# A change to a kernel

A Trainium2 kernel in raw Bass. Each change is traced through the code before it is run; then its result is given, and at the end why.

## The inputs

From the reference program:

~~~python
D_MODEL = 1024
BATCH = 1
SEQ = 256
DEPTH = 2
HEAD_DIM = 64
NSA_HEADS = 8
NSA_KV_HEADS = 2
NSA_GROUP = NSA_HEADS // NSA_KV_HEADS
MOBA_HEADS = 8
MIX_WIDTH = (NSA_HEADS + MOBA_HEADS) * HEAD_DIM
ROT_DIM = HEAD_DIM // 4
ROPE_THETA = 500000.0
CMP_LEN = 32
CMP_STRIDE = 16
CMP_HIDDEN = 256
SLC_BLOCK = 64
SLC_TOPN = 16
WINDOW = 512
MOBA_BLOCK = 256
MOBA_TOPK = 3
Q_BLOCK = 128
SLC_CHUNK = 128
MOBA_CHUNK = 32
D_FF = 2816
EPS = 1e-6
NEG = -1e30
FORCE_BONUS = 1e4
NSA_Q_COLS = NSA_HEADS * HEAD_DIM
NSA_KV_COLS = 3 * 2 * NSA_KV_HEADS * HEAD_DIM
NSA_GATE_COLS = NSA_HEADS * 3
MOBA_COLS = 3 * MOBA_HEADS * HEAD_DIM
IN_COLS = NSA_Q_COLS + NSA_KV_COLS + NSA_GATE_COLS + MOBA_COLS
RW_HEADS = 8
RW_HEAD_DIM = 64
RW_WIDTH = RW_HEADS * RW_HEAD_DIM
RW_DECAY_RANK = 64
RW_ICLR_RANK = 64
RW_GATE_RANK = 128
RW_COLS = 3 * RW_WIDTH + RW_DECAY_RANK + RW_ICLR_RANK + RW_GATE_RANK
RW_GN_EPS = 64e-5
RET_HEADS = 4
RET_QK_DIM = 64
RET_V_DIM = 128
RET_CHUNK = 128
def setup_inputs(seed=0):
    out = dict(first_inputs(seed))
    for name, value in second_inputs(seed + 1).items():
        if name != "x":
            out[name + "_2"] = value
    return out
def setup_inputs(seed=0):
    import zlib
    import numpy as np
    out = dict(_drawn_inputs(seed))
    spreads = {}
    factors = {'norm_ffn1': 3.579,
     'norm_mix': 4.318,
     'pos_ck': 8.0,
     'norm_ffn2': 4.128,
     'rw_w_up_2': 8.0,
     'rw_a0_2': 6.018,
     'rw_k_k_2': 4.867,
     'rw_k_a_2': 4.236,
     'rw_lnx_g_2': 5.402,
     'rw_lnx_b_2': 8.0,
     'sg_ln_g_2': 6.443,
     'sg_ln_b_2': 23.897,
     'ffn_conv_b_2': 4.942,
     'sg_b_2': 3.03}
    for name, (base, spread) in spreads.items():
        noise = np.random.default_rng([zlib.crc32(name.encode()), seed]).standard_normal(out[name].shape)
        drawn = base * np.exp(spread * noise) if base else spread * noise
        out[name] = __import__('jax').numpy.asarray(drawn.astype(out[name].dtype))
    for name, factor in factors.items():
        out[name] = (out[name] * factor).astype(out[name].dtype)
    return out
~~~

## The kernel

This version passes the check below. Parts that the changes do not touch are left out, as marked.

~~~python
from collections import Counter
from contextlib import ExitStack
import concourse.bass as bass
import numpy as np
from concourse import mybir
F32 = mybir.dt.float32
ALU = mybir.AluOpType
ACT = mybir.ActivationFunctionType
AX = mybir.AxisListType.X
P = 128
D = 1024
KT = D // P
S = 256
# ... lines 14 to 20 left out
GROUPS = 2
# ... lines 22 to 66 left out
def matmul3(pe, out, lhs, rhs, start, stop):
    pe.matmul(out, lhs[0], rhs[0], start=start, stop=False)
    pe.matmul(out, lhs[0], rhs[1], start=False, stop=False)
    return pe.matmul(out, lhs[1], rhs[0], start=False, stop=stop)
def matmul_halves(pe, out, lhs, rhs, **kind):
    for rows in (slice(0, DH), slice(DH, P)):
        last = pe.matmul(out[rows], lhs[:, rows], rhs, **kind)
# ... lines 74 to 81 left out
def norm_scalar(act, c, ph, t, before=None, between=None):
    s, n0 = ph.s, ph.n0
# ... lines 84 to 94 left out
    s, n0 = ph.s, ph.n0
# ... lines 96 to 119 left out
        last = pe.transpose(c.ps[banks[b]][:, (k - k0) * P:(k - k0 + 1) * P], c.h[:, t, k * P:(k + 1) * P], c.ident)
# ... lines 121 to 137 left out
def turned_high_scalar(act, c, banks, ph, high, of=BLOCKS):
    for b in of:
        act.wait_ge(ph.s["turned"], ph.n0["turned"] + b + 1)
        bank, out = turned_block(c, banks, high, b)
        act.activation(out, bank, ACT.Copy).then_inc(ph.s["hT_high"], 1)
def turned_low_vector(dve, c, banks, ph, high, low, of=BLOCKS):
    for b in of:
        dve.wait_ge(ph.s["hT_high"], ph.n0["hT_high"] + b + 1)
        bank, out = turned_block(c, banks, low, b)
        dve.tensor_tensor(out, bank, plain(turned_block(c, banks, high, b)[1]), ALU.subtract).then_inc(ph.s["hT_ready"], 1)
# ... lines 148 to 172 left out
class FfnMemory:
    def __init__(self, at, name, place):
        part = KT * FF_W
        def block(kind, col):
            return at(f"{name}_{kind}_{col}", col, [P, part], F32R if "split" in kind else F32)[:]
        self.hT = at(f"{name}_hT_split", place["hT"], [P, 2, KT, S], F32R)
        self.act = at(f"{name}_act_split", place["act"], [P, 2, 2, 2, S], F32R)
        self.arrived = [[block(f"arrived_gate_up{slot}", col) for col in cols] for slot, cols in enumerate(place["arrived"])]
        self.arrived_down = block("arrived_down", place["arrived_down"])
        self.parts = [[[block(f"split_gate_up{slot}", col) for col in cols] for cols in place["parts"][slot]] for slot in range(2)]
        self.down_parts = [[block("split_down", col) for col in cols] for cols in place["down_parts"]]
        if "taps" in place:
            self.taps = at(f"{name}_taps", place["taps"], [P, 2, CONV_W])
def blocks(first, *shape):
    width = KT * FF_W
    if not shape:
        return first
    step = width * int(np.prod(shape[1:]))
    return [blocks(first + n * step, *shape[1:]) for n in range(shape[0])]
def ffn_phase(nc, c, phase, mem, gain, weights, factor=0.5, conv=None, turn_banks=FIRST_BANKS, row_banks=(4, 5), same_as=None):
# ... lines 193 to 195 left out
    s, n0 = ph.s, ph.n0
    gu_loaded = (("gate0", "gate1"), ("up0", "up1"))
    hT_parts, act_parts = mem.hT, mem.act
# ... lines 199 to 202 left out
    hT = (hT_parts[:, 0], hT_parts[:, 1])
# ... lines 204 to 273 left out
    def scalar(act):
        def high_part(i, slot, n_loads, reuse, part):
# ... lines 276 to 278 left out
            act.activation(flat(w[part][slot][0]), arrived(part, slot), ACT.Copy).then_inc(s["gu_high"], 1)
# ... lines 280 to 282 left out
        def high_down(i, slot, reuse):
# ... lines 284 to 286 left out
            act.activation(flat(w[2][slot][0]), arrived(2, slot), ACT.Copy).then_inc(s["down_high"], 1)
        def high_first(part, h):
# ... lines 289 to 291 left out
            act.activation(w[part][0][0][:, ks], value, ACT.Copy).then_inc(s["up_high" if part else "gate_high"], 1)
        def copy_rows(t):
            act.wait_ge(s["rows_ready"], n0["rows_ready"] + t + 1)
            act.activation(c.h[:, t, 0:2 * S], c.ps[row_banks[t]][:], ACT.Copy).then_inc(s["rows_copied"], 1)
# ... lines 296 to 313 left out
        def step(i, slot, n_loads, reuse_down, first=False):
# ... lines 315 to 318 left out
            else:
                newest_tap(i - 2, slot, n_loads - 16)
                if not first:
                    high_down(i - 1, 1 - slot, reuse_down)
                silu_tapped(i - 2, slot)
                if first:
# ... lines 325 to 398 left out
    def vector(dve):
# ... lines 400 to 427 left out
        def step(i, slot, first=False):
# ... lines 429 to 432 left out
            else:
                older_taps(i - 2, slot)
                if not first:
                    low_down(i - 1, 1 - slot)
                product(i - 2, slot)
                if first:
# ... lines 439 to 481 left out
    def tensor(pe):
# ... lines 483 to 520 left out
        def hidden(i, slot, after_first=None):
            for f in range(2):
                bank = c.ps[2 * slot + f]
                for part in range(2):
# ... lines 525 to 528 left out
                    for k in range(KT):
                        last = matmul3(pe, bank[:, part * S:(part + 1) * S],
# ... lines 531 to 537 left out
        def down(i, slot, first=False):
            pe.wait_ge(s["down_split"], n0["down_split"] + i + 1)
            for f in range(2):
                pe.wait_ge(s["act_ready"], n0["act_ready"] + i * 2 + f + 1)
                for t in range(NT):
                    for half in range(2):
                        last = down_bank(slot, f, t, half, first and f == 0, False)
# ... lines 545 to 547 left out
        down(0, 0, first=True)
# ... lines 549 to 599 left out
class Ring:
    def __init__(self, ph, used, use_counts, arrived, parts):
        self.arrived, self.parts = arrived, parts
        self.s, self.n0, self.used, self.use_counts = ph.s, ph.n0, used, use_counts
    def load(self, sp, n, src):
# ... lines 605 to 607 left out
        sp.dma_start(self.arrived[n % RING][:, 0:width], src).then_inc(self.s[f"unit{n % RING}"], 16)
    def high(self, eng, n, width=UNIT, part=None):
        eng.wait_ge(self.s[f"unit{n % RING}"], self.n0[f"unit{n % RING}"] + 16 * (n // RING + 1))
        if n >= RING:
            eng.wait_ge(self.s[self.used], self.n0[self.used] + self.use_counts[n - RING])
        cols = slice(0, width) if part is None else slice(part * width // 4, (part + 1) * width // 4)
        eng.activation(self.parts[n % RING][0][:, cols], self.arrived[n % RING][:, cols], ACT.Copy
# ... lines 615 to 619 left out
        last = eng.tensor_tensor(self.parts[slot][1][:, cols], self.arrived[slot][:, cols],
                                 plain(self.parts[slot][0][:, cols]), ALU.subtract)
        if part in (None, 3):
            last.then_inc(self.s["unit_split"], 1)
    def operand(self, n, first, width):
        return tuple(self.parts[n % RING][lo][:, first:first + width] for lo in range(2))
RING_NAMES = " unit0 unit1 unit2 unit_high unit_split"
def both(parts, *index):
    return tuple(parts[(slice(None), lo, *index)] for lo in range(2))
FIRST_BASE = 45568
N_JOBS = 20
JOBS_FIRST = 10
N_WORK = 3 * NT * 4 * NH + 3 * NT * P + NT * NH
W_UNIT = KT * (2 * P + GATE_COLS)
def first_map(nc, c):
    def at(name, col, shape, dtype=F32):
        return nc.alloc_sbuf_tensor_at(name, shape, dtype, offset=FIRST_BASE + 4 * col)
    c.ffn = FfnMemory(at, "ffn", dict(hT=32, act=4128, arrived_down=6176, arrived=(blocks(9200, 2), blocks(23152, 2)),
                                      parts=(blocks(13296, 2, 2), blocks(27248, 2, 2)), down_parts=blocks(35440, 2, 2)))
    c.hT_parts = at("mixer_T_parts", 32, [P, 2, KT, S], F32R)
# ... lines 640 to 644 left out
    c.raw = at("raw", 12832, [P, N_TURNED, S])
# ... lines 646 to 651 left out
    c.units_arrived = [at(f"mixer_arrived{n}", col, [P, w]) for n, (col, w) in enumerate(zip((23152, 43632, 25200), widths))]
    c.units_parts = [[at(f"mixer_parts{n}_{lo}", col + lo * w, [P, w], F32R)[:] for lo in range(2)] for n, (col, w) in enumerate(zip((27248, 35440, 31344), widths))]
# ... lines 654 to 667 left out
CMP_T = N_ROT
N_TURNED = N_ROT + 4
W_IN = 2 * P + 4 * P + 2 * P + 2 * P + GATE_COLS + 3 * Q_COLS
WI_UNITS = [(n * 2 * P, 2 * P) for n in range(4)] + [(8 * P, 2 * P + GATE_COLS)]
WI_UNITS += [(10 * P + GATE_COLS + n * 2 * P, 2 * P) for n in range(6)]
def w_in_columns():
    def head(first, n):
        return list(range(first + n * DH, first + (n + 1) * DH))
# ... lines 676 to 693 left out
NSA_COUNTS = dict(gain_loaded=16, unit0=80, unit1=80, unit2=80, pos_loaded=32, wc1_loaded=32, wc2_loaded=64,
                  hid_turned=1, hid_copied=1, pad_ready=2, unit_high=60, copied=20, gelu_ready=1, exp_ready=48, pT_ready=48, cmp_exp=1,
# ... lines 696 to 702 left out
def nsa_phase(nc, c, gain, w_in, pos, w_c1, w_c2, w_out, same_as=None):
    ph = Phase(nc, "nsa",
                                "gain_loaded pos_loaded wc1_loaded wc2_loaded projected copied swapped sin_done rotated "
# ... lines 706 to 709 left out
    s, n0 = ph.s, ph.n0
# ... lines 711 to 713 left out
    jobs += [(5 + j // 2, j % 2 * P, "rotate", MQ_T + j) for j in range(8)]
    jobs += [(9 + half, 0, "values", 1 + half) for half in range(2)]
    N_IN = len(WI_UNITS)
    N_UNITS = N_IN + KT // 2
    assert len(jobs) == N_JOBS
    last_job = [max(i for i, job in enumerate(jobs) if job[0] == u) for u in range(N_IN)]
    ring = Ring(ph, "projected", [last + 1 for last in last_job] + [N_JOBS + 1], c.units_arrived, c.units_parts)
    rotated_jobs = [i for i, j in enumerate(jobs) if j[2] == "rotate"]
    at = 0
    def scratch(n):
        nonlocal at
        at += n
        return c.attention[:, at - n:at]
    units = attention_units()
    N_ATT = len(units)
    LAG = 3
    scores = [scratch(S) for _ in range(3)]
    BATCH = 4
    N_PLACES = 6
    probs = [scratch(S) for _ in range(4)] + [c.raw[:, n, :] for n in (KS_T, KW_T)]
    probsT = [scratch(S) for _ in range(3)] + [c.raw[:, CMP_T + n, :] for n in range(3)]
    low = scratch(NT * 4 * NH)
    total = scratch(NT * 4 * NH)
    weight = scratch(NT * 4 * NH)
    cs, cp, cpT = scratch(NT * P), scratch(NT * P), scratch(NT * P)
    c_low = scratch(NT * NH)
    parts = [c.branch_rows[:, b] for b in range(3)]
    o = c.h
    hid_bank = kv_bank = c.ps[4]
    ROOT_BANK = c.ps[5]
    KV_K, KV_V, CMP_S = 128, 192, 256
    NSA_T = 2 * NH
    MOBA = NT * NSA_T
    def n_done(t, b):
        return t * NSA_T + b * NH if b < 3 else MOBA + (t + 1) * NH
    def column(t, b, h):
        return (t * 4 + b) * NH + h
    def operands(t, b, h):
        if b == 3:
            rows = slice((h % 2) * DH, (h % 2 + 1) * DH)
            return rows, MQ_T + h // 2, MK_T + h // 2, 2 * P + h * DH
# ... lines 755 to 761 stand in the diff
        first = u // 2 % 2 * S
        return c.ps[1 + u % 2 * 2][:, first:first + (units[u][0] + 1) * P]
    def turned_place(u):
        return c.ps[7][:, u % 2 * S:u % 2 * S + (units[u][0] + 1) * P]
# ... lines 766 to 772 stand in the diff
    def job_of_piece(p):
        return (JOBS_FIRST + p // 2, p % 2 == 1) if p < 16 else (N_JOBS - 2 + (p - 16) // 4, p % 4 == 3)
    def width(n):
        return KT * WI_UNITS[n][1] if n < N_IN else 2 * D
    PIECE_AT = {u: p for p, u in enumerate(u for u in range(MOBA) if u % 4 != 3)}
    ENDS_AT = {u: job_of_piece(p)[0] for u, p in PIECE_AT.items() if job_of_piece(p)[1]}
    TURN_AT = {u + 1: job for u, job in ENDS_AT.items() if job < N_JOBS - 2}
    O_TURN = {31: 0, 40: 1, 47: 2}
    READ_AT = {12: (0, 1), 17: (0, 0), 20: (0, 2), 28: (1, 1), 30: (1, 0), 36: (1, 2)}
    BRANCH_ORDER = list(READ_AT.values())
    SUM_AT = {22: 0, 38: 1}
    OUT_STEPS = {34 + n: (0, n % 4, n // 4) for n in range(8)} | {44 + n: (1, n // 2, n % 2) for n in range(8)}
    SPLIT_AT = {u + q: (jobs[job][0] + RING, q) for u, job in ENDS_AT.items() if job == last_job[jobs[job][0]] for q in range(4)}
    SPLIT_AT |= {q: (jobs[JOBS_FIRST - 1][0] + RING, q) for q in range(4)}
    SPLIT_AT |= {47 + q: (N_UNITS - 1, q) for q in range(4)}
    N_STEPS = N_ATT + LAG + 1
    def sync(sp):
        prev, before = ph.prev.s, ph.prev.n0
        ph.prev.free_gain(sp)
        load_gain(sp, c, gain, s["gain_loaded"])
        at = 0
        sp.wait_ge(prev["gu_split"], before["gu_split"] + 2 * N_CHUNK - 2)
        for n in range(N_IN):
            ring.load(sp, n, w_in[:, at:at + width(n)])
            at += width(n)
            if n == RING - 1:
                for kv in range(2):
                    sp.dma_start(c.pos[:, kv, :], pos[kv].rearrange("(j u) d -> (u d) j", u=2),
                                 allow_slow_non_contiguous=True).then_inc(s["pos_loaded"], 16)
                sp.wait_ge(prev["gu_split"], before["gu_split"] + 2 * N_CHUNK)
                sp.dma_start(c.wc1[:, 1], w_c1[1].rearrange("(j p) n -> p j n", p=P)).then_inc(s["wc1_loaded"], 16)
                for kv in range(2):
                    for u in range(2):
                        sp.dma_start(c.wc2[:, kv, :, u], w_c2[kv].rearrange("(j p) n -> p j n", p=P)).then_inc(s["wc2_loaded"], 16)
            if n == RING:
                sp.wait_ge(prev["bank_done"], before["bank_done"] + 2 * NT)
                sp.dma_start(c.wc1[:, 0], w_c1[0].rearrange("(j p) n -> p j n", p=P)).then_inc(s["wc1_loaded"], 16)
        for n in range(N_IN, N_UNITS):
            ring.load(sp, n, w_out[(n - N_IN) * P:(n - N_IN + 1) * P, :])
    def gpsimd(pool):
        pool.wait_ge(ph.prev.s["act_ready"], ph.prev.n0["act_ready"] + 2 * N_CHUNK)
        pool.memset(c.hid, 0.0).then_inc(s["pad_ready"], 1)
        pool.memset(c.kc[:], 0.0).then_inc(s["pad_ready"], 1)
    def scalar(act):
        def copy_job(i):
            unit, _, kind, to = jobs[i]
            bank = job_bank(i)
            act.wait_ge(s["projected"], n0["projected"] + i + 1)
            if kind == "rotate":
                last = act.activation(c.raw[:, to, :], bank[:, 0:S], ACT.Copy)
            elif kind == "both_ways":
                act.wait_ge(s["scaled"], n0["scaled"] + i + 1)
                for g in range(GROUPS):
                    rows = slice(g * DH, (g + 1) * DH)
                    act.activation(c.raw[0:DH, to + g, :], c.raw[rows, MQ_T + i, :], ACT.Copy)
                    last = act.activation(c.raw[DH:P, to + g, 0:S - 1], c.raw[rows, MQ_T + i, 1:S], ACT.Copy)
            elif kind == "tokens":
                root = c.stat[:, 4 + to:5 + to]
                act.activation(c.gates[:, to], bank[:, 2 * P:2 * P + GATE_COLS], ACT.Sigmoid, scale=root)
                last = act.activation(c.vtok[:, to, 0:2 * P], bank[:, 0:2 * P], ACT.Copy, scale=root)
            else:
                for t in range(NT):
                    last = act.activation(c.vtok[:, t, to * S:(to + 1) * S], bank[:, t * S:(t + 1) * S], ACT.Copy,
                                          scale=c.stat[:, 4 + t:5 + t])
            last.then_inc(s["copied"], 1)
        def high_after(i):
            unit = jobs[i][0]
            if i == last_job[unit]:
                ring.high(act, unit + RING, width(unit + RING))
        def exponent(u):
            keys = (units[u][0] + 1) * P
            col = column(*units[u])
            act.wait_ge(s["masked"], n0["masked"] + u + 1)
            if u >= N_PLACES:
                act.wait_ge(s["p_turned"], n0["p_turned"] + u - N_PLACES + 1)
            act.activation(probs[u % N_PLACES][:, 0:keys], scores[u % 3][:, 0:keys], ACT.Exp, scale=-1.0,
                           bias=low[:, col:col + 1], accum_out=total[:, col:col + 1]).then_inc(s["exp_ready"], 1)
        def copy_probs(u):
            keys = (units[u][0] + 1) * P
            act.wait_ge(s["p_turned"], n0["p_turned"] + u // 2 * 2 + 2)
            if u >= N_PLACES:
                act.wait_ge(s["added"], n0["added"] + u - N_PLACES + 1)
            act.activation(probsT[u % N_PLACES][:, 0:keys], turned_place(u), ACT.Copy).then_inc(s["pT_ready"], 1)
        def o_high(n):
            t, ks = o_part(n)
            act.wait_ge(s["o_turned"], n0["o_turned"] + n + 1)
            act.wait_ge(s["projected"], n0["projected"] + N_JOBS)
            act.activation(c.hT_parts[:, 0, ks, t * P:(t + 1) * P], o_bank(n)[:].rearrange("p (k n) -> p k n", k=4),
                           ACT.Copy).then_inc(s["oT_high"], 1)
        def squares(t, half):
            n, cols = 2 * t + half, slice(half * D // 2, (half + 1) * D // 2)
            ph.prev.x_ready(act, t, half)
            act.activation(c.raw[:, 2 * n:2 * n + 2, :].rearrange("p a n -> p (a n)"), c.x[:, t, cols], ACT.Square,
                           accum_out=c.stat[:, n:n + 1]).then_inc(s["sumsq_ready"], 1)
        def first_high(*of):
            turned_high_scalar(act, c, FIRST_BANKS, ph, c.hT_parts[:, 0], of)
# ... lines 869 to 884 left out
        for i in range(JOBS_FIRST):
            copy_job(i)
            if 1 < i < JOBS_FIRST - 1:
# ... lines 888 to 891 left out
        for u in range(N_STEPS):
# ... lines 893 to 901 left out
            if u in SPLIT_AT:
                unit, part = SPLIT_AT[u]
                ring.high(act, unit, width(unit), part)
# ... lines 905 to 908 left out
    def vector(dve):
# ... lines 910 to 917 left out
        def low_after(i):
            unit = jobs[i][0]
            if i == last_job[unit]:
                ring.low(dve, unit + RING, width(unit + RING))
        def rotate(i):
            n, to = rotated_jobs.index(i), jobs[i][3]
            part = c.cos_part[:, n % 2]
            dve.wait_ge(s["copied"], n0["copied"] + i + 1)
            dve.stream_shuffle(c.rot[:, to, :], c.raw[:, to, :], PARTNER).then_inc(s["swapped"], 1)
            dve.tensor_tensor(part, c.raw[:, to, :], c.cos_rooted, ALU.mult)
            dve.wait_ge(s["swapped"], n0["swapped"] + n + 1)
            dve.tensor_tensor(c.rot[:, to, :], c.rot[:, to, :], c.sin_rooted, ALU.mult).then_inc(s["sin_done"], 1)
            dve.wait_ge(s["sin_done"], n0["sin_done"] + n + 1)
            dve.tensor_tensor(c.rot[:, to, :], c.rot[:, to, :], part, ALU.add).then_inc(s["rotated"], 1)
        def key_columns():
            dve.wait_ge(s["copied"], n0["copied"] + 2)
            dve.wait_ge(s["pos_loaded"], n0["pos_loaded"] + 32)
            for v in range(2):
                first = CMP_T + 2 * v
                raw = c.raw[:, first:first + GROUPS, :].rearrange("p g (m j r) -> p g r j m", r=2, j=8)
                for jh in range(2):
                    js = slice(8 * jh, 8 * jh + 8)
                    add = c.pos[:, v, js].unsqueeze(1).unsqueeze(3).to_broadcast([P, GROUPS, 8, N_CMP])
                    last = dve.tensor_tensor(c.kcols[:, v, js].rearrange("p j g n -> p g j n"),
                                             raw[:, :, 0, :, jh:jh + N_CMP], add, ALU.add)
# ... lines 943 to 978 left out
        def compressed_sums():
# ... lines 980 to 984 left out
            for t in range(NT):
                col = column(t, 0, 0)
                last = dve.tensor_reduce(total[:, col:col + NH], cp4[:, t], AX, ALU.add)
# ... lines 988 to 1026 left out
        def mask(u):
            t, b, h = units[u]
            keys = (t + 1) * P
            col = column(t, b, h)
# ... lines 1031 to 1033 left out
            dve.tensor_tensor_reduce(scores[u % 3][:, 0:keys], score_place(u), c.causal[:, S - keys:S],
                                     -SCALE, 3e38, ALU.add, ALU.min, low[:, col:col + 1]).then_inc(s["masked"], 1)
        def o_low(n):
            t, ks = o_part(n)
            dve.wait_ge(s["oT_high"], n0["oT_high"] + n + 1)
            oT_high, oT_low = both(c.hT_parts, ks, slice(t * P, (t + 1) * P))
# ... lines 1040 to 1054 left out
        def scale_both(i):
            dve.wait_ge(s["projected"], n0["projected"] + i + 1)
            dve.tensor_tensor(c.raw[:, MQ_T + i, :], job_bank(i)[:, 0:S], c.roots, ALU.mult).then_inc(s["scaled"], 1)
        turned_low_vector(dve, c, FIRST_BANKS, ph, c.hT_parts[:, 0], c.hT_parts[:, 1], (2, 3))
# ... lines 1059 to 1067 left out
        for i in range(JOBS_FIRST):
            if i - 2 in rotated_jobs:
                rotate(i - 2)
            if i < JOBS_FIRST - 1:
# ... lines 1072 to 1074 left out
        for u in range(N_STEPS):
# ... lines 1076 to 1090 left out
            if u - 1 in TURN_AT:
                rotate(TURN_AT[u - 1])
            if u - 1 in SPLIT_AT:
                unit, part = SPLIT_AT[u - 1]
                ring.low(dve, unit, width(unit), part)
            if u in READ_AT:
                gate_weights(*READ_AT[u])
            if u - 1 in READ_AT:
                read_branch(*READ_AT[u - 1])
            if u in SUM_AT:
                sum_branches(SUM_AT[u])
            if u == MOBA + NH + LAG + 2:
                moba(0)
            if u in (39, 43):
                half = (u - 39) // 4
                cols = slice(half * 512, half * 512 + 512)
                dve.wait_ge(s["nsa_out"], n0["nsa_out"] + half + 1)
                dve.tensor_tensor(c.x[:, 0, cols], out_bank(0, 0, half)[:], c.x[:, 0, cols], ALU.add
                                  ).then_inc(s["nsa_added"], 1)
        moba(1)
        o_low(3)
        for t in range(NT):
            for half in range(2):
                b = 2 * t + half
                dve.wait_ge(s["out_ready"], n0["out_ready"] + b + 1)
                if b == 0:
                    dve.wait_ge(s["nsa_added"], n0["nsa_added"] + 2)
                cols = slice(half * 512, half * 512 + 512)
                dve.tensor_tensor(c.x[:, t, cols], out_bank(t, 4, half)[:], c.x[:, t, cols], ALU.add).then_inc(s["residual_done"], 1)
                if t and half == 0:
                    ph.nxt.vector_between(dve)
            if t == 0:
                ph.nxt.vector_split(dve)
            ph.nxt.vector_norm(dve, t)
    def tensor(pe):
        if ph.start:
            ph.start.tables_ready(pe)
        turn_block(pe, c, FIRST_BANKS, ph, 2)
        keep_clock(pe, c, 6)
        turn_block(pe, c, FIRST_BANKS, ph, 3)
        pe.wait_ge(s["hT_ready"], n0["hT_ready"] + 3)
# ... lines 1132 to 1138 stand in the diff
            for k in ks:
                if i == 0 and k == KT // 2:
                    pe.wait_ge(s["hT_ready"], n0["hT_ready"] + 4)
                last = matmul3(pe, job_bank(i)[:, 0:S], ring.operand(unit, k * n_cols + col, P), both(c.hT_parts, k),
                               k == 0, k == KT - 1)
            return last
        def token_job(i, t, ks, first):
            unit = jobs[i][0]
            n_cols = WI_UNITS[unit][1]
            for k in ks:
                last = matmul3(pe, job_bank(i)[:, first:first + n_cols], both(c.hT_parts, k, slice(t * P, (t + 1) * P)),
                               ring.operand(unit, k * n_cols, n_cols), k == 0, k == KT - 1)
            return last
        def turn_roots():
            pe.wait_ge(s["rstd_ready"], n0["rstd_ready"] + 2)
            for t in range(NT):
                last = pe.transpose(ROOT_BANK[:, t * P:(t + 1) * P], c.spread[:, t, :], c.ident)
            last.then_inc(s["roots_turned"], 1)
        def hidden_rows(q):
            pe.wait_ge(s["kcols_ready"], n0["kcols_ready"] + 1)
            pe.wait_ge(s["wc1_loaded"], n0["wc1_loaded"] + 32)
            for j in range(4 * q, 4 * q + 4):
                for v in range(2):
                    for f in range(2):
                        first = (2 * v + f) * 32
                        last = pe.matmul(hid_bank[first:first + GROUPS * N_CMP, 0:P], c.kcols[:, v, j].rearrange("p g n -> p (g n)"),
                                         c.wc1[:, v, j, f * P:(f + 1) * P], start=(j == 0), stop=(j == CJ - 1),
                                         skip_group_check=True)
            return last
        def turn_hidden():
            pe.wait_ge(s["gelu_ready"], n0["gelu_ready"] + 1)
            pe.transpose(hid_bank[:, CMP_S:CMP_S + P], c.hid_rows, c.ident).then_inc(s["hid_turned"], 1)
        for i in range(JOBS_FIRST):
            begin_job(i)
            if jobs[i][2] == "tokens":
                last = token_job(i, jobs[i][3], range(KT), 0)
            else:
                last = turned_job(i, range(KT))
            last.then_inc(s["projected"], 1)
            if i == 1:
                turn_roots()
            if i >= JOBS_FIRST - 4:
                last = hidden_rows(i - JOBS_FIRST + 4)
        last.then_inc(s["hid_ready"], 1)
        def half_job(p):
            job, whole = job_of_piece(p)
            if p < 16:
                if p % 2 == 0:
# ... lines 1187 to 1206 left out
        def compressed_scores(t, half):
            pe.wait_ge(s["kv_copied"], n0["kv_copied"] + 2)
            out = c.ps[4][:, CMP_S + t * P:CMP_S + (t + 1) * P].rearrange("p (g r n) -> p r g n", g=GROUPS, r=REP)
            for r in (2 * half, 2 * half + 1):
                last = pe.matmul(out[:, r], c.raw[:, Q_T + r, t * P:(t + 1) * P], c.kc[:], start=True, stop=True)
# ... lines 1212 to 1220 left out
                pe.wait_ge(s["branch_read"], n0["branch_read"] + BRANCH_ORDER.index((0, 0)) + 1)
            pe.matmul(c.ps[4][:], cpT[:, t * P:(t + 1) * P], c.vc[:].rearrange("p h d -> p (h d)"), start=True, stop=True
                      ).then_inc(s["cmp_summed"], 1)
        def score_four(u):
            t = units[u][0]
            if u == 0:
                pe.wait_ge(s["rotated"], n0["rotated"] + 6)
                pe.wait_ge(s["copied"], n0["copied"] + JOBS_FIRST)
            elif u == MOBA:
                pe.wait_ge(s["rotated"], n0["rotated"] + len(rotated_jobs))
            if u:
                pe.wait_ge(s["masked"], n0["masked"] + u)
            for v in range(u, u + 4):
                rows, q, k, _ = operands(*units[v])
                last = pe.matmul(score_place(v), c.rot[rows, q, t * P:(t + 1) * P],
                                 c.rot[rows, k, 0:(t + 1) * P], start=True, stop=True)
            last.then_inc(s["scored"], 4)
        def turn_pair(u):
            t = units[u][0]
            pe.wait_ge(s["exp_ready"], n0["exp_ready"] + u + 2)
            if u:
                pe.wait_ge(s["pT_ready"], n0["pT_ready"] + u)
            for v in (u, u + 1):
                for kt in range(t + 1):
                    keys = slice(kt * P, (kt + 1) * P)
                    last = pe.transpose(turned_place(v)[:, keys], probs[v % N_PLACES][:, keys], c.ident)
            last.then_inc(s["p_turned"], 2)
        def add(u):
            t, b, h = units[u]
            v = operands(t, b, h)[3]
            pe.wait_ge(s["pT_ready"], n0["pT_ready"] + u + 1)
            if t and b < 3:
                pe.wait_ge(s["branch_read"], n0["branch_read"] + BRANCH_ORDER.index((0, b)) + 1)
            elif b == 3:
                pe.wait_ge(s["branch_read"], n0["branch_read"] + BRANCH_ORDER.index((1, t)) + 1)
            for kt in range(t + 1):
                last = matmul_halves(pe, sum_bank(t, b)[:, h * DH:(h + 1) * DH],
                                     probsT[u % N_PLACES][:, kt * P:(kt + 1) * P],
                                     c.vtok[:, kt, v:v + DH], start=(kt == 0), stop=(kt == t))
            last.then_inc(s["added"], 1)
        def turn_o(n):
# ... lines 1262 to 1267 stand in the diff
        def out_rows(t, k, half):
            pe.wait_ge(s["unit_split"], n0["unit_split"] + N_IN + k // 2 + 1)
            pe.wait_ge(s["oT_ready"], n0["oT_ready"] + k // 4 * NT + t + 1)
            first, final = k == 0 or (t == 0 and k == 4), k == KT - 1 or (t == 0 and k == 3)
            if t == 0 and k == 0:
                pe.wait_ge(s["copied"], n0["copied"] + N_JOBS)
            elif t == 1 and k == 0:
                pe.wait_ge(s["nsa_added"], n0["nsa_added"] + half + 1)
            elif first:
                pe.wait_ge(s["moba_done"], n0["moba_done"] + 1)
                pe.wait_ge(s["masked"], n0["masked"] + N_ATT)
            last = matmul3(pe, out_bank(t, k, half)[:], both(c.hT_parts, k, slice(t * P, (t + 1) * P)),
                           ring.operand(N_IN + k // 2, k % 2 * D + half * 512, 512), first, final)
            if t == 0 and k == 3:
                last.then_inc(s["nsa_out"], 1)
            elif t == 1 and k == 1 and half == 1:
                last.then_inc(s["projected"], 1)
            elif k == KT - 1:
                last.then_inc(s["out_ready"], 1)
        for u in range(N_STEPS):
            if u < N_ATT and u % 4 == 0:
                score_four(u)
            if u in PIECE_AT:
                half_job(PIECE_AT[u])
            if u == 0:
                turn_hidden()
            if u in OUT_STEPS:
                out_rows(*OUT_STEPS[u])
            if u > LAG and u % 2 == 0:
                turn_pair(u - LAG - 1)
            if u > LAG and (u - LAG) % BATCH == 0:
                for v in range(u - LAG - BATCH, u - LAG):
                    add(v)
            if u == 1:
                compressed_kv()
            if u in (3, 5):
                for half in range(2):
                    compressed_scores((u - 3) // 2, half)
            if u == 11:
                compressed_turn()
            if u == 14:
# ... lines 1309 to 1333 left out
    def vector_between(dve):
        turned_low_vector(dve, c, FIRST_BANKS, ph, c.hT_parts[:, 0], c.hT_parts[:, 1], (0, 1))
# ... lines 1336 to 1390 left out
def build(nc, a, out):
    with ExitStack() as ctx:
# ... lines 1393 to 1401 left out
        c.ps = [ctx.enter_context(nc.psum_tensor(f"bank{i}", [P, 512], F32)) for i in range(8)]
        first = constants()
        shared = Tables(nc, "shared", {k: first.pop(k) for k in SHARED}, a["constants_shared"], SHARED_BASE)
        c.ident, c.eps = shared.of["ident"], shared.of["eps"]
        tables = Tables(nc, "first", first, a["constants"], TABLES_BASE)
# ... lines 1407 to 1409 left out
        c2.half_sems, c2.x, c2.h, c2.stat, c2.work, c2.gain, c2.ps = c.half_sems, c.x, c.h, c.stat, c.work, c.gain, c.ps
# ... lines 1411 to 1427 left out
        before.nxt, ph.prev = ph, before
# ... lines 1429 to 1565 left out
def second_constants():
# ... lines 1567 to 1577 left out
    for h in range(RET_H):
        first = np.where(i >= j, gamma[h] ** np.maximum(i - j, 0), 0)
        c[f"ret_decay{h}"] = np.concatenate([first, first[:, :P]], 1).astype(np.float32)
    s, t = np.arange(P)[:, None], np.arange(P)[None, :]
    before, until = (s < t).astype(np.float32), (s <= t).astype(np.float32)
# ... lines 1583 to 1598 left out
def second_map(nc, c):
    def at(name, col, shape, dtype=F32):
        return nc.alloc_sbuf_tensor_at(name, shape, dtype, offset=SECOND_BASE + 4 * col)
    c.hT_parts = at("normed_T_parts", 9344, [P, 2, KT, S], F32R)
# ... lines 1603 to 1621 left out
    c.units_arrived = [at(f"rw_project_arrived{n}", col, [P, UNIT])[:] for n, col in enumerate((36656, 38704, 40752))]
    c.units_parts = [[at(f"rw_project_parts{n}_{lo}", col, [P, UNIT], F32R)[:] for lo, col in enumerate(cols)]
                     for n, cols in enumerate(((24272, 26320), (28368, 34512), (30416, 32464)))]
    c.first_arrived = [at(f"first_project_arrived{n}", col, [P, UNIT])[:] for n, col in enumerate((28368, 40752, 36560))]
    c.first_parts = [[at(f"first_project_parts{n}_{lo}", col, [P, UNIT], F32R)[:] for lo, col in enumerate(cols)]
# ... lines 1627 to 1639 left out
    c.half_arrived = [at(f"mix_arrived{n}", col, [P, HALF_UNIT])[:] for n, col in enumerate((40752, 41776, 36560))]
    c.half_parts = [at(f"mix_parts{n}", col, [P, 2, HALF_UNIT], F32R) for n, col in enumerate((30416, 32464, 24272))]
# ... lines 1642 to 1647 left out
class HalfUnits:
    NAMES = "half0 half1 half2 half_high half_split used"
# ... lines 1650 to 1662 left out
    def high(self, act, n):
        act.wait_ge(self.s[f"half{n % RING}"], self.loads_of(n))
        if n >= RING:
            act.wait_ge(self.s["used"], self.used_of(n - RING))
        act.activation(self.parts[n % RING][:, 0], self.arrived[n % RING], ACT.Copy).then_inc(self.s["half_high"], 1)
    def low(self, dve, n):
        dve.wait_ge(self.s["half_high"], self.split_of(n))
        high, low = both(self.parts[n % RING])
        dve.tensor_tensor(low, self.arrived[n % RING], plain(high), ALU.subtract).then_inc(self.s["half_split"], 1)
    def operand(self, n, first, width):
        return tuple(self.parts[n % RING][:, lo, first:first + width] for lo in range(2))
def rw_project_phase(nc, c, gain, w_in, vecs, w_up, a_up, g_up, halves, mix_w, spatial, arrived, parts, half_after):
    ph = Phase(nc, "rw_project", "gain_loaded vecs_loaded low_loaded "
                               "projected copied keep_ready mixed "
# ... lines 1677 to 1682 left out
    jobs += [(1 + n // 2, n % 2 * P, "rw", to) for n, to in enumerate(
# ... lines 1684 to 1692 left out
    ring = Ring(ph, "projected", [last + 1 for last in last_job], arrived, parts)
# ... lines 1694 to 1701 left out
    def mixed_place(to):
        which, j = to
        return c.thin[:, j, :] if which == "thin" else rw3[which][:, j]
    def mix_column(to):
        m = mu_of[to[0]] + to[1]
        return slice(m, m + 1)
    def sync(sp):
        prev, before = ph.prev.s, ph.prev.n0
# ... lines 1710 to 1728 left out
        for n, unit in enumerate(half_after):
            sp.wait_ge(s["unit_split"], unit + 1)
# ... lines 1731 to 1740 left out
    def scalar(act):
# ... lines 1742 to 1746 left out
        def first_high(b):
            turned_high_scalar(act, c, FIRST_BANKS, ph, c.hT_parts[:, 0], (b,))
# ... lines 1749 to 1775 left out
        turned_high_scalar(act, c, FIRST_BANKS, ph, c.hT_parts[:, 0], (2, 3))
# ... lines 1777 to 1782 left out
        def copies(lo, hi):
            for i in range(lo, hi):
                unit, _, kind, to = jobs[i]
                act.wait_ge(s["projected"], i + 1)
                bank = c.ps[bank_of[i]]
                if kind == "rw":
                    last = act.activation(mixed_place(to), bank[:, 0:S], ACT.Copy, scale=own[:, mix_column(to)])
                elif kind == "ret":
                    last = act.activation(c.ret_raw[:, to], bank[:, 0:S], ACT.Copy, scale=1.0 if to < 2 else DH**-0.5)
                else:
                    src, cols = bank[:].rearrange("p (t n) -> p t n", t=NT), slice(to * S, (to + 1) * S)
                    dst, func = {"ret_v": (c.ret_v, ACT.Copy), "ret_g": (c.ret_g, ACT.Silu),
                                 "sg_u": (sg[:, :, 0], ACT.Gelu), "sg_v": (sg[:, :, 1], ACT.Gelu)}[kind]
                    last = act.activation(dst[:, :, cols], src, func)
                last.then_inc(s["copied"], 1)
                if i == last_job[unit] and unit + RING < N_UNITS:
                    ring.high(act, unit + RING)
# ... lines 1800 to 1809 left out
        for which, bias in ((LW, c.w0), (A_, c.a0)):
            for j in range(PAIRS):
                bank = c.ps[(4 if which == LW else 6) + j // 2]
                act.wait_ge(s["small_ready"], 1 if which == LW else 2)
                act.activation(rw3[which][:, j], bank[:, (j % 2) * S:(j % 2 + 1) * S], ACT.Sigmoid,
                               bias=bias[:, j:j + 1]).then_inc(s["z_ready"], 1)
        copies(10, RET)
        for t in range(NT):
            act.wait_ge(s["v_turned"], t + 1)
            act.activation(c.vt[:, t], c.ps[2 + t][:], ACT.Copy)
# ... lines 1820 to 1825 left out
        for t in range(NT):
            act.wait_ge(s["g_ready"], t + 1)
            act.activation(c.gt[:, t], c.ps[6 + t][:], ACT.Copy)
        copies(LATE, LATE + 3)
        act.wait_ge(s["copied"], LATE + 3)
        act.wait_ge(s["rotated"], 4)
        for t in range(NT):
            if t:
                act.wait_ge(s["sg_summed"], t)
            act.activation(c.sg_squares, sg[:, t, 1], ACT.Copy, accum_out=c.st[:, 16 + t:17 + t]).then_inc(s["sg_summed"], 1)
# ... lines 1836 to 1847 left out
    def vector(dve):
# ... lines 1849 to 1860 left out
        turned_low_vector(dve, c, FIRST_BANKS, ph, c.hT_parts[:, 0], c.hT_parts[:, 1], (2, 3))
# ... lines 1862 to 1865 left out
        def mix(i):
            to = jobs[i][3]
            out = mixed_place(to)[:, 1:]
            dve.wait_ge(s["copied"], i + 1)
            dve.scalar_tensor_tensor(out, c.ps[bank_of[i]][:, 0:S - 1], c.mu[:, mix_column(to)], out,
# ... lines 1871 to 1913 left out
        def rotate(n):
            cos = c.work[:, (n % 2) * S:(n % 2 + 1) * S]
            dve.wait_ge(s["copied"], RET + n + 1)
# ... lines 1917 to 1969 left out
    def tensor(pe):
        turn_tile(pe, c, FIRST_BANKS, ph, 0)
        keep_clock(pe, c, 12)
        def first_rows(t, half):
            pe.wait_ge(s["hT_ready"], 2 * t + half + 1)
            for k in range(half * 4, half * 4 + 4):
                last = matmul3(pe, c.ps[bank_of[0]][:, t * S:(t + 1) * S], both(c.hT_parts, k, slice(t * P, (t + 1) * P)),
                               ring.operand(0, k * S, S), k == 0, k == KT - 1)
# ... lines 1978 to 1987 left out
        def project(lo, hi):
            for i in range(lo, hi):
                unit, col, kind, to = jobs[i]
                bank = c.ps[bank_of[i]]
                pe.wait_ge(s["unit_split"], unit + 1)
# ... lines 1993 to 1995 left out
                if before is not None:
                    if jobs[before][2] == "rw":
                        pe.wait_ge(s["mixed"], before)
                    else:
                        pe.wait_ge(s["copied"], before + 1)
                if kind in ("rw", "ret"):
                    for k in range(KT):
                        last = matmul3(pe, bank[:, 0:S], ring.operand(unit, k * S + col, P), both(c.hT_parts, k),
                                       k == 0, k == KT - 1)
                else:
                    for t in range(NT):
                        for k in range(KT):
                            last = matmul3(pe, bank[:, t * S:(t + 1) * S], both(c.hT_parts, k, slice(t * P, (t + 1) * P)),
                                           ring.operand(unit, k * S, S), k == 0, k == KT - 1)
# ... lines 2010 to 2060 left out
    def first_low(dve, b):
        turned_low_vector(dve, c, FIRST_BANKS, ph, c.hT_parts[:, 0], c.hT_parts[:, 1], (b,))
# ... lines 2063 to 2120 left out
def scan_mix_phase(nc, c, lnx_g, lnx_b, ring, mix_w):
# ... lines 2122 to 2130 left out
    half_split, used = ring.s["half_split"], ring.s["used"]
# ... lines 2132 to 2194 left out
    def scalar(act):
        def after(m):
            kind, f, b = PIECES[m]
            if kind == "gate" and b == 2:
                act.wait_ge(used, ring.used_of(m))
# ... lines 2200 to 2206 left out
        def gated(m):
            f = PIECES[m][1]
            act.wait_ge(used, ring.used_of(m))
            act.activation(sig0[:, f - 1:f + 1], c.ps[GATE0_BANKS[f // 2]][:].rearrange("p (f n) -> p f n", f=2),
                           ACT.Sigmoid).then_inc(s["gated0"], 1)
        def eye_half(ch):
            act.activation(octet(z, ch), eye, ACT.Copy).then_inc(s["eye_ready"], 1)
        def branch_high(i):
            t = i % NT
            act.wait_ge(s["y_turned"], i + 1)
            act.activation(c.y_parts[:, 0, i // NT, :, t * P:(t + 1) * P], branch_bank(i), ACT.Copy).then_inc(s["y_high"], 1)
# ... lines 2218 to 2229 left out
        def copy_inverse(n):
            act.wait_ge(s["x_turned"], n + 1)
            bank = c.ps[2 + n] if n < NT else c.ps[6 + n % 2]
            act.activation(x[:, n % NT * 4:n % NT * 4 + 4], bank[:].rearrange("p (i n) -> p i n", n=P), ACT.Copy
                           ).then_inc(s["x_copied"], 1)
        for e in range(2):
            act.wait_ge(s["crossed"], 1)
            act.activation(cross.rearrange("p (c e j) n -> p c e (j n)", c=NT, e=2)[:, :, e],
                           c.ps[2 + e][DH:P].rearrange("p (c n) -> p c n", c=NT), ACT.Copy).then_inc(s["cross_copied"], 1)
# ... lines 2239 to 2241 left out
        act.activation(b_rows, c.ps[6][:], ACT.Copy).then_inc(s["b_copied"], 1)
        act.activation(h_rows, c.ps[7][:], ACT.Copy).then_inc(s["b_copied"], 1)
        act.wait_ge(s["rhs_ready"], 1)
        act.activation(rhs[0], c.ps[4][:], ACT.Copy).then_inc(s["rhs_copied"], 1)
        def copy_inner(n):
            for e in range(2):
# ... lines 2248 to 2250 left out
                act.activation(inner[:, n % 2, e * 256:e * 256 + 256], c.ps[2 + e][:, 0:256], ACT.Copy
# ... lines 2252 to 2260 left out
        def copy_join(ch):
            act.wait_ge(s["joined"], ch + 1)
            act.activation(octet(join, ch), bank_units(6 + ch)[0:DH], ACT.Copy).then_inc(s["join_copied"], 1)
        def copy_w(ch, i):
            act.wait_ge(s["w_ready"], 2 * ch + i + 1)
            act.activation(w_rows[ch][block(i)], c.ps[2 + i][block(i)], ACT.Copy).then_inc(s["w_copied"], 1)
# ... lines 2267 to 2273 left out
        def turned_high(t):
            act.wait_ge(s["rw_turned"], t + 1)
            act.activation(c.y_rw_parts[:, 0, :, t * P:(t + 1) * P], bank4(2 + t), ACT.Copy).then_inc(s["rw_high"], 1)
# ... lines 2277 to 2284 left out
        act.activation(rhs[1], c.ps[7][:], ACT.Copy).then_inc(s["rhs_copied"], 1)
# ... lines 2286 to 2303 left out
        def merged_high(p):
            act.wait_ge(s["merged0"], p + 1)
            act.activation(c.merged_parts[:, 0, 2 * p:2 * p + 2], merged[:, 2 * p:2 * p + 2], ACT.Copy
# ... lines 2307 to 2312 left out
    def vector(dve):
# ... lines 2314 to 2319 left out
        def after(m):
            kind, f, b = PIECES[m]
            if kind == "branch" and b == 1:
                dve.wait_ge(used, ring.used_of(m))
# ... lines 2324 to 2335 left out
        def keep(ch, j):
            dve.wait_ge(s["zeroed"], 3 if ch else 1)
            for e in range(2):
                u, bank = unit_of(ch, e, j), c.ps[6 + e]
                dve.wait_ge(s["scored"], ch * PAIRS + j + 1)
                dve.copy_predicated(pairs_of[:, u], c.rw_mask[:, P:4 * P].bitcast(mybir.dt.uint32), bank[:, 0:3 * P]
                                    ).then_inc(s["kept"], 1)
        def keep_blocks(ch):
            dve.wait_ge(s["zeroed"], 2)
            dve.wait_ge(s["eye_ready"], ch + 1)
            for e in range(2):
                units4, bank = slice(unit_of(ch, e, 0), unit_of(ch, e, 0) + 4), bank_units(2 + e)
                dve.wait_ge(s["scored_t"], ch + 1)
                dve.copy_predicated(a_blocks[:, units4], c.below.bitcast(mybir.dt.uint32).unsqueeze(1)
                                    .to_broadcast([P, 4, DH]), bank[:, 0:4])
                dve.copy_predicated(z[:, units4], c.level0_t.bitcast(mybir.dt.uint32).unsqueeze(1)
                                    .to_broadcast([P, 4, DH]), bank[:, 4:8]).then_inc(s["kept_t"], 1)
        def branch_low(i):
            t = i % NT
            dve.wait_ge(s["y_high"], i + 1)
            high, low_part = both(c.y_parts, i // NT, slice(None), slice(t * P, (t + 1) * P))
# ... lines 2357 to 2462 left out
        def turned_low(t):
            dve.wait_ge(s["rw_high"], t + 1)
            high, low_part = both(c.y_rw_parts, slice(None), slice(t * P, (t + 1) * P))
# ... lines 2466 to 2491 left out
        for p in range(KT // 2):
            two = slice(2 * p, 2 * p + 2)
            bank = c.ps[BRANCH0_BANKS[p]][:].rearrange("p (f n) -> p f n", f=2)
            dve.wait_ge(used, ring.used_of(FIRST_BR0 + p))
            dve.wait_ge(s["gated0"], p + 1)
            dve.tensor_tensor(sig0[:, two], sig0[:, two], bank, ALU.mult).then_inc(s["weighed0"], 1)
# ... lines 2498 to 2517 left out
    def tensor(pe):
        def gate(m):
            _, f, b = PIECES[m]
            pe.wait_ge(half_split, ring.split_of(m))
            if b:
                bank, at = c.ps[0], (b - 1) * S
                if f >= 1 and b == 1:
                    pe.wait_ge(s["sig_ready"], f)
            else:
                bank, at = c.ps[GATE0_BANKS[f // 2]], f % 2 * S
# ... lines 2528 to 2535 left out
            for k in range(KT):
                last = matmul3(pe, bank[:, at:at + S], ring.operand(m, k * P, P), both(c.hT_parts, k), k == 0, k == KT - 1)
            last.then_inc(used, 1)
        def branches(m):
# ... lines 2540 to 2544 left out
            for b in range(2):
                for k in range(4):
                    last = matmul3(pe, c.ps[1][:, b * S:(b + 1) * S], ring.operand(m, (b * 4 + k) * P, P),
                                   both(c.y_parts, b, k), k == 0, k == 3)
            last.then_inc(used, 1)
        def branch0(m):
# ... lines 2551 to 2555 left out
            for i in range(2):
                for k in range(4):
                    last = matmul3(pe, c.ps[BRANCH0_BANKS[p]][:, i * S:(i + 1) * S], ring.operand(m, (i * 4 + k) * P, P),
                                   both(c.y_rw_parts, k), k == 0, k == 3)
            last.then_inc(used, 1)
        def out_rows(m):
# ... lines 2562 to 2567 left out
            last.then_inc(used, 1)
        def out_tile(m, t, part):
            _, k, _ = PIECES[m]
            last = matmul3(pe, c.ps[4 + 2 * t + part][:], both(c.merged_parts, k, slice(t * P, (t + 1) * P)),
                           ring.operand(m, part * 512, 512), k == 0, k == KT - 1)
# ... lines 2573 to 2585 left out
        def ret_score(h):
# ... lines 2587 to 2589 left out
            bank = c.ps[2 + h % 2]
            pe.matmul(bank[:, 0:S], c.ret_rot[heads, 2 + tile, 0:P], c.ret_rot[heads, tile, :], start=True, stop=True)
            pe.matmul(bank[:, S:S + P], c.ret_rot[heads, 2 + tile, P:S], c.ret_rot[heads, tile, P:S],
# ... lines 2593 to 2646 left out
        def turn_pairs(bank, ch):
            for i in range(4):
                last = pe.transpose(bank[:, i * P:(i + 1) * P], z_pairs[:, ch * 4 + i], c.ident)
# ... lines 2650 to 2847 left out
        last = l + 1 == DEPTH
# ... lines 2849 to 2885 left out
def laid_out(a):
# ... lines 2887 to 2892 left out
    a["w_in"] = np.concatenate([by_partition(w_in[:, :, col:col + n]) for col, n in WI_UNITS], 2)
    a["w_out"] = a["w_out"].reshape(DEPTH, KT // 2, 2, P, D).transpose(0, 1, 3, 2, 4).reshape(DEPTH, KT // 2 * P, -1)
    w_in_2 = a["w_in_2"].copy()
    for col in (RET_OFF, RET_OFF + RET_H * DH):
        w_in_2[:, :, col:col + RET_H * DH] = a["w_in_2"][:, :, [col + d for d in RET_ORDER]]
# ... lines 2898 to 2914 left out
    a["w_in_2"] = np.concatenate([by_partition(a["w_in_2"][:, :, col:col + 2 * P]) for col in PROJECT_COLS], 1)
# ... lines 2916 to 2934 left out
~~~

## The check

Each version is built for the chip and then run in the instruction-level simulator with its race detector on. The run must end, and the outputs must be finite and agree with the reference within bounds. A version can fail by a data race, a semaphore race, a deadlock, NaN or inf, wrong values, a read of memory that it has not written, or a refusal by the build. The simulator fills memory that was never written with NaN and refuses most reads of bytes that still belong to an earlier tile.

## Change 1, to the kernel above

~~~diff
--- before.py
+++ after.py
@@ -755,7 +755,7 @@
         g = h // REP
         return slice(g * DH, (g + 1) * DH), Q_T + h % REP, (KS_T, KW_T)[b - 1], (b - 1) * P + g * DH
     def job_bank(i):
-        return c.ps[i % 4 if i < JOBS_FIRST else 0]
+        return c.ps[i % 4 if i < JOBS_FIRST else i % 2 * 2]
     def sum_bank(t, b):
         return c.ps[4 + b] if b < 3 else c.ps[4 + t]
     def score_place(u):
@@ -766,7 +766,7 @@
     def out_bank(t, k, half):
         return c.ps[(4, 1)[half] if t == 0 and k >= 4 else (0, 2)[half]]
     def o_bank(n):
-        return c.ps[(2, 6, 6, 6)[n]]
+        return c.ps[(0, 6, 6, 6)[n]]
     def o_part(n):
         return n % 2, slice(n // 2 * 4, n // 2 * 4 + 4)
     N_PIECES = 24
@@ -1132,7 +1132,7 @@
         def begin_job(i):
             pe.wait_ge(s["unit_split"], n0["unit_split"] + jobs[i][0] + 1)
             if i >= 4:
-                pe.wait_ge(s["copied"], n0["copied"] + (i - 3 if i < JOBS_FIRST else i))
+                pe.wait_ge(s["copied"], n0["copied"] + (i - 3 if i < JOBS_FIRST else i - 1))
         def turned_job(i, ks):
             unit, col, _, _ = jobs[i]
             n_cols = WI_UNITS[unit][1]
@@ -1262,6 +1262,8 @@
             t, ks = o_part(n)
             done = "nsa_done" if n < NT else "moba_done"
             pe.wait_ge(s[done], n0[done] + t + 1)
+            if n == 0:
+                pe.wait_ge(s["copied"], n0["copied"] + N_JOBS - 1)
             for k in range(ks.start, ks.stop):
                 last = pe.transpose(o_bank(n)[:, (k - ks.start) * P:(k - ks.start + 1) * P], o[:, t, k * P:(k + 1) * P], c.ident)
             last.then_inc(s["o_turned"], 1)
~~~

### Trace

1. The hunks:
   - `job_bank`: jobs 10 to 19 go from PSUM bank 0 to banks 0 and 2 in turn.
   - `o_bank`: turn 0 goes from bank 2 to bank 0.
   - `begin_job`: from job 10 on, the `copied` wait drops from i to i-1.
   - `turn_o`: for n == 0, a wait on `copied` ≥ `N_JOBS - 1` = 19 is added.

2. Bank sequence. Job 10 → 0, 11 → 2, 12 → 0, 15 → 2, 18 → 0, 19 → 2. Jobs 0 to 9 use i % 4, so job 8 is the last early user of bank 0 and job 6 of bank 2. Scores sit in banks 1 and 3, turned probabilities in bank 7, and sums in 4 to 6.

3. Is each reused bank read out before it is overwritten? `begin_job(10)` waits for 9 copies, jobs 0 to 8, so job 8 has left bank 0. `begin_job(11)` waits for 10, which covers job 6. `begin_job(15)` waits for 14, jobs 0 to 13, and job 13 was the previous user of bank 2. `begin_job(19)` waits for 18, jobs 0 to 17, and 17 was in bank 2. Every job i needs job i-2 copied, exactly what i-1 counts. `copied` is raised by `last.then_inc(s["copied"], 1)` in `copy_job`, on ScalarE alone, whose queue the Trainium skill (PSUM) calls strict FIFO. No other increment can fill the count.

4. Can a bank collision arise from the looser wait? While ScalarE copies job 14 from bank 0, TensorE may write job 15 into bank 2. The banks differ, so the skill's bank × quadrant rule is kept. A job's own accumulation is split over pieces, but the printed work between pieces goes to banks 1, 3, 4 to 7, so no `start` from it clears the group's bits.

5. When do the last jobs finish? `PIECE_AT` skips u % 4 == 3: piece 19 falls at u = 25 and ends job 18; piece 20 at u = 26 starts job 19; piece 23 at u = 30 ends it. `O_TURN` places turn 0 at 31. Bank 0 then last held job 18.

6. Does turn 0 overwrite job 18? The new wait needs 19 copies, jobs 0 to 18. That covers bank 0; job 19 may still be pending in bank 2, which turn 0 no longer touches. The old wait in `begin_job(19)` already asked for 19 copies at u = 26, so asking at 31 adds no earlier dependency. The copy of 18 depends on `projected` 19, reached at u = 25. No cycle appears.

7. Is bank 0 free for the output rows? At u = 34, `out_rows(0, 0, 0)` waits `oT_ready` ≥ 1, `unit_split`, and `copied` ≥ 20. `o_high(0)` reads `o_bank(0)` after `o_turned`, and the low part follows `oT_high`; the increment of `oT_ready` lies in omitted lines, but it is the completion signal for that operand. In the version before, that bank was reused at u = 38 behind the same kind of wait. Reads of bank 0 thus precede the matmul that needs their result.

8. Is bank 2 free for half 1? At u = 38, `out_rows(0, 0, 1)` again has t == 0 and k == 0, so it waits `copied` ≥ 20, and job 19 has been read. For t = 1 the `nsa_added` waits guard both banks as before. Turns 1 to 3 stay in bank 6.

9. Do data buffers other than banks depend on the dropped copy? `c.raw[:, to, :]` has its own row per rotated job, and `vtok` its own columns. `cos_part[:, n % 2]` is used on VectorE behind `copied` i+1. `Ring.high` waits on `projected`, whose order is unchanged. `score_four(MOBA)` waits for all rotations. `o_high` still waits `projected` ≥ 20 before overwriting `hT_parts`. The `vtok` columns of job 19 were never covered by a `begin_job` wait.

10. Any other user of bank 2 between u = 0 and 31? `hid_bank` and `kv_bank` are bank 4, `ROOT_BANK` is 5, the compressed scores and sum use bank 4. The destination of `compressed_turn` at u = 11 is in the omitted lines. If it were bank 2, it would meet job 13's copy or job 15. Nothing printed puts it there, and the question stays open.

11. The riskiest new access is turn 0 writing bank 0 after job 18, closed by the `N_JOBS - 1` wait; the later matmul is closed by `oT_ready`. The printed counts all agree, and only the omitted compressed turn leaves a doubt about a conflict in bank 2. The forecast is a pass.

Verdict before the run: it passes the check (chance of passing: 77 in 100).

### Result

The version passed the check.

## Why change 1 passed

A near version failed with a data race:

~~~text
PsumBankConflict: PSUM bank conflict (core 0): Activation READ(bank0) and the earlier PE WRITE(bank0) both use PSUM bank 0, partitions 0-31, and nothing orders them: the earlier instruction is PE instruction #1743 and engine Activation is only synchronized with PE instructions through #1727.
Prior Instruction I-5702 :  PE Matmult out=[dt.float32@bank0_set+256:[[512, 128], [1, 256]]] in=[dt.float32r@mixer_T_parts_71_set+768:[[4096, 128], [1, 256]], dt.float32r@mixer_parts2_1_91_set+896:[[2048, 128], [1, 128]]] start_tensor_calc=False stop_tensor_calc=False tile_size=(128, 128) tile_position=(0, 0) 
[cut]
~~~

From that version to this one:

~~~diff
--- before.py
+++ after.py
@@ -756,8 +756,5 @@
         return slice(g * DH, (g + 1) * DH), Q_T + h % REP, (KS_T, KW_T)[b - 1], (b - 1) * P + g * DH
     def job_bank(i):
-        return c.ps[i % 4 if i < JOBS_FIRST else 2 if i == N_JOBS - 1 else 0]
-    def job_place(i):
-        first = i % 2 * S if JOBS_FIRST <= i < N_JOBS - 2 else 0
-        return job_bank(i)[:, first:first + S]
+        return c.ps[i % 4 if i < JOBS_FIRST else i % 2 * 2]
     def sum_bank(t, b):
         return c.ps[4 + b] if b < 3 else c.ps[4 + t]
@@ -823,5 +820,5 @@
             act.wait_ge(s["projected"], n0["projected"] + i + 1)
             if kind == "rotate":
-                last = act.activation(c.raw[:, to, :], job_place(i), ACT.Copy)
+                last = act.activation(c.raw[:, to, :], bank[:, 0:S], ACT.Copy)
             elif kind == "both_ways":
                 act.wait_ge(s["scaled"], n0["scaled"] + i + 1)
@@ -1136,6 +1133,5 @@
             pe.wait_ge(s["unit_split"], n0["unit_split"] + jobs[i][0] + 1)
             if i >= 4:
-                used = i - 3 if i < JOBS_FIRST else i if i == N_JOBS - 2 else i - 1
-                pe.wait_ge(s["copied"], n0["copied"] + used)
+                pe.wait_ge(s["copied"], n0["copied"] + (i - 3 if i < JOBS_FIRST else i - 1))
         def turned_job(i, ks):
             unit, col, _, _ = jobs[i]
@@ -1144,5 +1140,5 @@
                 if i == 0 and k == KT // 2:
                     pe.wait_ge(s["hT_ready"], n0["hT_ready"] + 4)
-                last = matmul3(pe, job_place(i), ring.operand(unit, k * n_cols + col, P), both(c.hT_parts, k),
+                last = matmul3(pe, job_bank(i)[:, 0:S], ring.operand(unit, k * n_cols + col, P), both(c.hT_parts, k),
                                k == 0, k == KT - 1)
             return last
~~~

The riskiest point is `begin_job`, whose wait on `copied` falls to `i - 1`. TensorE may then start job i while ScalarE still copies job i-1. It holds because `c.ps[i % 4 if i < JOBS_FIRST else i % 2 * 2]` puts neighbouring late jobs in banks 0 and 2. The count i-1 covers jobs 0 to i-2, and so the last user of the bank.

The near version had the same loosened wait for jobs 10 to 17, but kept them all in bank 0, in alternate halves through `job_place`. Its message shows PE writing bank 0 at +256, the half of an odd job, while Activation reads bank 0 unordered. The slot-2 operand at +896 fits k = 3 and column 128, so likely job 11 or 17 being written while job 10 or 16 is copied; the message does not name the jobs.

The deciding rule is that a conflict is per bank and quadrant, not per address. The message applies it, and the Trainium skill (PSUM) gives it, disjoint columns included. On a chip the near version would risk `PSUM_COLLISION` and wrong data (not run there).

Turn 0 moved to bank 0, where job 18 was last. `N_JOBS - 1` copies cover jobs 0 to 18, while job 19 may still sit in bank 2.

The trace in hindsight. The forecast was right. Steps 3 and 4 decided it, with step 6 for turn 0. Step 3 is false in "Every job i needs job i-2 copied": job 11 needs job 6, the last user of bank 2, since job 9 used bank 1. Its wait for 10 copies covers that, so nothing breaks. The piece numbers recount correctly: job 18 ends at u = 25, job 19 runs from u = 26 to 30.

Step 7 rested on the left-out lines that raise `oT_ready`. Step 10 left the bank of `compressed_turn` open. The pass settles both for the checker, showing no unordered access there.

To carry over. When a double-buffered PSUM result lets the next matmul start before the previous copy ends, check that the two places are in different banks or quadrants, as two column halves of one bank in the same quadrant still conflict, and that the count covers the previous user of the same bank.
